# A change to a kernel

A Trainium2 kernel in raw Bass. Each change is traced through the code before it is run; then its result is given, and at the end why.

## The inputs

From the reference program:

~~~python
D_MODEL = 1024
BATCH = 1
SEQ = 512
DEPTH = 1
CHUNK = 64
EPS = 1e-6
D_MIX = D_MODEL
CONV_K = 4
SSD_HEADS = 8
SSD_HEAD_DIM = 64
SSD_DIM = SSD_HEADS * SSD_HEAD_DIM
SSD_GROUPS = 2
SSD_STATE = 128
SSD_CONV_DIM = SSD_DIM + 2 * SSD_GROUPS * SSD_STATE
ATT_HEADS = 4
ATT_KV_HEADS = 2
ATT_HEAD_DIM = 64
ATT_DIM = ATT_HEADS * ATT_HEAD_DIM
ATT_KV_DIM = ATT_KV_HEADS * ATT_HEAD_DIM
WINDOW = 128
WIN_CHUNKS = WINDOW // CHUNK
GDN_HEADS = 4
GDN_HEAD_K = 64
GDN_HEAD_V = 64
GDN_KDIM = GDN_HEADS * GDN_HEAD_K
GDN_DIM = GDN_HEADS * GDN_HEAD_V
GDN_CONV_DIM = 2 * GDN_KDIM + GDN_DIM
FF = ((8 * D_MODEL // 3 + 255) // 256) * 256
IN_SIZES = (ATT_DIM, ATT_KV_DIM, ATT_KV_DIM,
            SSD_DIM, SSD_CONV_DIM, SSD_HEADS,
            GDN_CONV_DIM, GDN_DIM, GDN_HEADS, GDN_HEADS)
IN_COLS = sum(IN_SIZES)
DEPTH_2 = 2
HEAD_DIM = 64
H_A = 8
KV_RANK = 128
H_IDX = 8
D_IDX = 64
TOPK_MAX = 256
H_B = 8
Q_BLOCK = 128
N_BUCKETS = 32
T5_MAX_DIST = 128
G_C = 8
CHUNK_2 = 128
def setup_inputs(seed=0):
    out = dict(first_inputs(seed))
    for name, value in second_inputs(seed + 1).items():
        if name != "x":
            out[name + "_2"] = value
    return out
def setup_inputs(seed=0):
    import zlib
    import numpy as np
    out = dict(_drawn_inputs(seed))
    spreads = {}
    factors = {'attn_sinks': 7.189, 'ssd_conv_b': 3.073, 'od_sgu_g_2': 8.0, 'od_sgu_b_2': 3.572}
    for name, (base, spread) in spreads.items():
        noise = np.random.default_rng([zlib.crc32(name.encode()), seed]).standard_normal(out[name].shape)
        drawn = base * np.exp(spread * noise) if base else spread * noise
        out[name] = __import__('jax').numpy.asarray(drawn.astype(out[name].dtype))
    for name, factor in factors.items():
        out[name] = (out[name] * factor).astype(out[name].dtype)
    return out
~~~

## The kernel

This version passes the check below. Parts that the changes do not touch are left out, as marked.

~~~python
import math
from contextlib import ExitStack
import numpy as np
import concourse.bass as bass
from concourse import mybir
ALU = mybir.AluOpType
ACT = mybir.ActivationFunctionType
F32 = mybir.dt.float32
F32R = mybir.dt.float32r
AXX = mybir.AxisListType.X
NEG = -1.0e30
TAKEN = -3.0e38
ALPHA = 4.0 ** 0.25
def rng(a, n):
    return list(range(a, a + n))
def weight_plan():
    plan = []
    def feat(name, layer, *tiles):
        cols = [c for t in tiles for c in t]
        plan.append((name, layer, 0, 8, cols))
    def tok(name, layer, cols, kt=8):
        step = min(kt, 2048 // len(cols))
        sizes = [step] * (kt // step)
        if kt % step:
            sizes.insert(max(len(sizes) - 2, 1), kt % step)
        k = 0
        for n in sizes:
            plan.append((name, layer, k, n, cols))
            k += n
# ... lines 30 to 59 left out
    def conv_ffn(layer):
        for m in range(22):
            feat("ffn_w_up_2", layer, rng(128 * m, 128), rng(2816 + 128 * m, 128))
        for h in range(2):
            tok("ffn_w_down_2", layer, rng(512 * h, 512), 22)
# ... lines 65 to 67 left out
    for j in range(4):
        feat(w, 0, rng(1536 + 128 * j, 128), rng(2048 + 128 * j, 128))
    for j in range(2):
        feat(w, 0, rng(1024 + 256 * j, 128), rng(1024 + 256 * j + 128, 128))
    for j in range(2):
        feat(w, 0, rng(256 * j, 128), rng(256 * j + 128, 128))
    for h in range(2):
        tok("od_w_o_2", 0, rng(512 * h, 512))
    conv_ffn(1)
    return plan
def chunk_width(c):
    return c[3] * (256 if c[0] == "gate_up" else len(c[4]))
RATE1 = 1.0
RATE2 = 1.0
COLS = {}
NCOLS = 0
for _n, _w in [("pre_mix", 8), ("pre_ffn", 8), ("ssd_cw", 32), ("ssd_cb", 8), ("gdn_cw", 24), ("gdn_nw", 1),
               ("ln_g", 32), ("ln_b", 32), ("od_cw", 12), ("b_f", 1), ("eps6", 1), ("eps5", 1),
               ("fcw0", 132), ("fcw1", 132)]:
    COLS[_n] = NCOLS
    NCOLS += _w
def build(nc, ins, out, taps=None):
    plan = weight_plan()
    offs = [0]
    for c in plan:
        offs.append(offs[-1] + 128 * chunk_width(c))
    u_dram = nc.dram_tensor("u_scratch", (8, 384), F32, kind="Internal").ap()
    ctx = ExitStack()
    with ctx:
        names = [0]
        base = (nc.sbuf_base + 63) // 64 * 64
        def at(offset, shape, dt=F32):
            names[0] += 1
            return nc.alloc_sbuf_tensor_at(f"t{names[0]}", shape, dt, offset=base + offset)
        class Region:
            def __init__(self, start, end):
                self.at, self.end = start, end
            def __call__(self, shape, dt=F32):
                n = 4
                for s in shape[1:]:
                    n *= s
                n = (n + 63) // 64 * 64
                assert self.at + n <= self.end, (self.at, n, self.end)
                t = at(self.at, shape, dt)
                self.at += n
                return t
        TOP = nc.sbuf_usable_end - base
        R0 = Region(0, TOP)
        raw = [R0([128, 2048]) for _ in range(2)]
        wH = [R0([128, 2048], F32R) for _ in range(2)]
        wL = [R0([128, 2048], F32R) for _ in range(2)]
# ... lines 119 to 122 left out
        U = R0([128, 128])
        ones = R0([128, 128])
# ... lines 125 to 128 left out
        BIG = R0.at
        ps = [ctx.enter_context(nc.psum_tensor(f"ps{i}", [128, 512], F32)) for i in range(8)]
        bank = [[] for _ in range(8)]
        def take(*ids):
            r = []
            for i in ids:
                r += bank[i]
                bank[i] = []
            return r
        def put(i, *toks):
            bank[i] = bank[i] + list(toks)
        sems = {}
        def sem(name):
            sems[name] = ctx.enter_context(nc.semaphore(name))
            return name
        class Queue:
            def __init__(self, name):
                self.sem, self.n, self.items = sem("s_" + name), 0, []
            def add(self, fn, after, sig=True):
                if sig:
                    self.n += 1
                self.items.append((list(after), fn, sig))
                return (self.sem, self.n) if sig else None
            def emit(self, eng):
                seen = {}
                for after, fn, sig in self.items:
                    for t in after:
                        if t is not None and seen.get(t[0], 0) < t[1]:
                            eng.wait_ge(sems[t[0]], t[1])
                            seen[t[0]] = t[1]
                    i = fn(eng)
                    if sig is True:
                        i.then_inc(sems[self.sem], 1)
                    elif sig:
                        i.then_inc(sems[sig], 16)
        PE, VE, SE, GE, SP = Queue("pe"), Queue("ve"), Queue("se"), Queue("ge"), Queue("sp")
        ndma = [0]
        def dma(dst, src, after=(), name=None, count=1, q=SP):
            if name is None:
                ndma[0] += 1
                name = sem(f"d{ndma[0]}")
            q.items.append((list(after), lambda e: e.dma_start(dst, src), name))
            return (name, 16 * count)
        def mm(o, l, r, start, stop, after=(), sig=False):
            return PE.add(lambda e: e.matmul(o, l, r, start=start, stop=stop), after, sig)
        def tr(o, i, after=(), sig=False):
            n = i.shape[0]
            return PE.add(lambda e: e.transpose(o, i, ident[0:n, 0:n]), after, sig)
        def act(o, i, f, after=(), bias=None, scale=None, accum=None):
            kw = {}
            if bias is not None:
                kw["bias"] = bias
            if scale is not None:
                kw["scale"] = scale
            if accum is not None:
                kw["accum_out"] = accum
            return SE.add(lambda e: e.activation(o, i, f, **kw), after)
        def cpa(o, i, after=()):
            return act(o, i, ACT.Copy, after)
        def tt(o, a, b, op, after=(), q=VE):
            return q.add(lambda e: e.tensor_tensor(o, a, b, op), after)
        def ts(o, a, s1, s2, op0, op1=ALU.bypass, after=(), q=VE):
            if s2 is None:
                return q.add(lambda e: e.tensor_scalar(o, a, s1, None, op0), after)
            return q.add(lambda e: e.tensor_scalar(o, a, s1, s2, op0, op1), after)
        def stt(o, a, s, b, op0, op1, after=()):
            return VE.add(lambda e: e.scalar_tensor_tensor(o, a, s, b, op0, op1), after)
        def cpv(o, i, after=(), q=VE):
            return q.add(lambda e: e.tensor_copy(o, i), after)
        def rec(o, i, after=()):
            return VE.add(lambda e: e.reciprocal(o, i), after)
        def red(o, i, op, after=(), negate=None):
            return VE.add(lambda e: e.tensor_reduce(o, i, AXX, op, negate=negate), after)
        def mset(o, v, after=(), q=VE):
            return q.add(lambda e: e.memset(o, v), after)
        def tap(name, ap, after):
            if name == "chain":
                if taps is not None and "log" in taps: taps["log"].append((ap, after))
                return
            if taps is not None and name in taps:
                d = dma(taps[name], ap, after)
                for q in (PE, VE, SE, GE, SP):
                    q.items.append(([d], lambda e: None, False))
        def col(name, j=0):
            return cols[:, COLS[name] + j:COLS[name] + j + 1]
        d_cols = dma(cols[:, :], ins["cols"])
        d_x = [dma(x[:, i, :], ins["x"][0, 128 * i:128 * i + 128, :]) for i in range(4)]
        d_id = dma(ident[:, :], ins["ident"])
        d_U = dma(U[:, :], ins["triu"])
        d_brow = dma(brow[:, 0:48], ins["brow"].partition_broadcast(128).rearrange("p a n -> p (a n)"))
        t_ones = mset(ones[:, :], 1.0)
        raw_free = [[], []]
        hl_free = [[], []]
        landed = {}
        halves = {}
        w_sem = [sem("d_w0"), sem("d_w1")]
        def load(c):
            if c >= len(plan):
                return
            n = chunk_width(plan[c])
            r = c % 2
            src = ins["wbig"][offs[c]:offs[c + 1]].rearrange("(p n) -> p n", p=128)
            landed[c] = dma(raw[r][:, 0:n], src, raw_free[r], w_sem[r], c // 2 + 1)
        def split(c, q=VE):
            if c >= len(plan) or c in halves:
                return
            n = chunk_width(plan[c])
            r = c % 2
            a = act(wH[r][:, 0:n], raw[r][:, 0:n], ACT.Copy, [landed[c]] + hl_free[r])
            b = tt(wL[r][:, 0:n], raw[r][:, 0:n], wH[r][:, 0:n].bitcast(F32), ALU.subtract, [landed[c], a] + hl_free[r], q=q)
            raw_free[r] = [b]
            halves[c] = [a, b]
            load(c + 2)
        load(0)
        load(1)
        chunk = [0]
        def weights(j=0):
            split(chunk[0])
            split(chunk[0] + 1)
            c = chunk[0] + j
            n = chunk_width(plan[c])
            r = c % 2
            k = plan[c][3]
            return (c, wH[r][:, 0:n].rearrange("p (k c) -> p k c", k=k),
                    wL[r][:, 0:n].rearrange("p (k c) -> p k c", k=k), halves[c])
        def weights_done(tok):
            hl_free[chunk[0] % 2] = [tok]
            chunk[0] += 1
        def need(ready, k, tiles):
            if isinstance(ready, dict):
                return [t for i in tiles for t in ready[i, k // 4]]
            return ready[k]
        class Background:
            def __init__(self):
                self.chains, self.rate, self.credit, self.turn = [], 0.0, 0.0, 0
            def add(self, chain, rate=None):
                self.chains.append(chain)
                if rate is not None:
                    self.rate = rate
            def advance(self):
                c = self.chains[self.turn % len(self.chains)]
                for _ in c:
                    tap("chain", c.__name__, len(PE.items))
                    self.turn += 1
                    return
                self.chains.remove(c)
            def step(self):
                self.credit += self.rate
                while self.credit >= 1 and self.chains:
                    self.credit -= 1
                    self.advance()
                if not self.chains:
                    self.credit = 0.0
            def finish(self):
                while self.chains:
                    self.advance()
        bg = Background()
        def feat_chunk(ready, banks, use):
            c, H, L, w = weights()
            nt = plan_cols(c) // 128
            for t in range(nt):
                b = banks[t]
                s = slice(128 * t, 128 * t + 128)
                after = w + take(b)
                for k in range(8):
                    mm(ps[b][:, :], H[:, k, s], hH[:, k, :], k == 0, False, after + need(ready, k, range(4)))
                    after = []
                    mm(ps[b][:, :], H[:, k, s], hL[:, k, :], False, False)
                    m = mm(ps[b][:, :], L[:, k, s], hH[:, k, :], False, k == 7, (), k == 7)
                    if k % 2 == 1 and k < 7:
                        bg.step()
                if t == nt - 1:
                    weights_done(m)
                use(t, b, m)
                bg.step()
            return m
        def plan_cols(c):
            return 256 if plan[c][0] == "gate_up" else len(plan[c][4])
        def feat_lead(ready, banks, use, between):
            parts = [weights(0), weights(1)]
# ... lines 309 to 326 left out
        def tok_group(lH, lL, kt, ready, banks, use, tail=False, between={}):
            k0 = 0
            while k0 < kt:
                parts = [weights()]
                nk, n = plan[chunk[0]][3], len(plan[chunk[0]][4])
                at_k = [k0, k0 + nk]
                two = tail and k0 + nk < kt and k0 + nk + plan[chunk[0] + 1][3] == kt
                if two:
                    parts.append(weights(1))
                k_end = k0 + sum(plan[p[0]][3] for p in parts)
                for i in range(4):
                    b = banks[i]
                    s = slice(128 * i, 128 * i + 128)
                    for j, (c, H, L, w) in enumerate(parts):
                        after = w + (take(b) if at_k[j] == 0 else [])
                        nk = plan[c][3]
                        for k in range(nk):
                            kk = at_k[j] + k
                            mm(ps[b][:, 0:n], lH[:, kk, s], H[:, k, :], kk == 0, False, after + need(ready, kk, (i,)))
                            after = []
                            mm(ps[b][:, 0:n], lH[:, kk, s], L[:, k, :], False, False)
                            m = mm(ps[b][:, 0:n], lL[:, kk, s], H[:, k, :], False, kk == kt - 1, (), k == nk - 1)
                            if k % 4 == 3 and k < nk - 1:
                                bg.step()
                        if i == 3:
                            weights_done(m)
                            if two and j == 0:
                                split(c + 2, GE)
                        if j == len(parts) - 1 and k_end == kt:
                            use(i, b, m)
                        if k_end == kt and (i, j) in between:
                            between[i, j]()
                        bg.step()
                k0 = k_end
            return m
        def split_ht(k, src, after, free, cs=slice(0, 512), gain=None):
            if gain is None:
                a = act(hH[:, k, cs], src, ACT.Copy, after + free)
                b = tt(hL[:, k, cs], src, hH[:, k, cs].bitcast(F32), ALU.subtract, [a] + after + free)
            else:
                a = act(hH[:, k, cs], src, ACT.Identity, after + free, scale=gain)
                b = stt(hL[:, k, cs], src, gain, hH[:, k, cs].bitcast(F32), ALU.mult, ALU.subtract, [a] + after + free)
            return [a, b]
        def row(slot, j, after=()):
            return dma(rows[slot][:, :], ins["rows"][j:j + 1, :].partition_broadcast(128).rearrange("p a n -> p (a n)"), after)
        def turn(i, src, toks, free, ready):
            for j in range(2):
                b = ((0, 1), (2, 4), (5, 6), (3, 7))[i][j]
                after = take(b) + toks + [d_id]
                for k in range(4):
                    m = tr(ps[b][:, 128 * k:128 * k + 128], src[:, 512 * j + 128 * k:512 * j + 128 * k + 128], after, k == 3)
                    after = []
                ready[i, j] = split_ht(slice(4 * j, 4 * j + 4), ps[b][:, :].rearrange("p (k n) -> p k n", k=4), [m], free,
                                       slice(128 * i, 128 * i + 128))
                put(b, *ready[i, j])
        def rms_scale(i, o, src, toks, gain, free, junk, at_):
            a = act(junk, src, ACT.Square, toks + free, accum=st[:, at_ + i:at_ + 1 + i])
            a = act(st[:, at_ + 4 + i:at_ + 5 + i], st[:, at_ + i:at_ + 1 + i], ACT.Sqrt, [a, d_cols], bias=col("eps6"), scale=1.0 / 1024)
            a = rec(st[:, at_ + 8 + i:at_ + 9 + i], st[:, at_ + 4 + i:at_ + 5 + i], [a])
            return stt(o, src, st[:, at_ + 8 + i:at_ + 9 + i], rows[gain[0]][:, :], ALU.mult, ALU.mult, [a, gain[1]])
        R = Region(BIG, TOP)
        GD = R.at
        xn = R([128, 4, 1024])
        R = Region(GD + 30720, TOP)
# ... lines 391 to 404 left out
        AS = R.at
        R = Region(AS, TOP)
# ... lines 407 to 410 left out
        S = R([128, 4, 256])
        PT = R([128, 8, 128])
        sx = R([128, 5, 4])
        R = Region(GD, GD + 6144)
# ... lines 415 to 426 left out
        tk = {}
        def small_use(i, b, m):
            a1 = cpa(vtm[:, i, :], ps[b][:, 0:128], [m])
            a2 = cpa(sm[:, i, :], ps[b][:, 128:144], [m])
            a3 = act(gz[:, i, :], ps[b][:, 144:400], ACT.Silu, [m])
            put(b, a1, a2, a3)
            tk["v", i], tk["sm", i], tk["gz", i] = a1, a2, a3
# ... lines 434 to 438 left out
        def conv4(b, m, o, w, bias):
            j = n_conv[0] % 4
            n_conv[0] += 1
            y = y_tmp[j]
            p = ps[b]
            a = act(y, p[:, :], ACT.Identity, [m, d_cols] + y_free[j], scale=cols[:, w + 3:w + 4])
            for d in range(1, 4):
                a = stt(y[:, d:512], p[:, 0:512 - d], cols[:, w + 3 - d:w + 4 - d], y[:, d:512], ALU.mult, ALU.add, [a])
            put(b, a)
            kw = {} if bias is None else {"bias": bias}
            a = act(o[:, :], y, ACT.Silu, [a], **kw)
            y_free[j] = [a]
            return a
        def v3(t, n=12):
            return t.rearrange("p (i h) -> p i h", h=n)
# ... lines 454 to 558 left out
        def h64(t):
            return t.rearrange("p (h d) -> p h d", d=64)
        def bc64(t):
            return t.unsqueeze(2).broadcast_to([128, 8, 64])
        R = Region(AS, TOP)
# ... lines 564 to 567 left out
        SM = R([128, 2, 128])
# ... lines 569 to 656 left out
        def hd(t):
            return t.rearrange("p i (h d) -> p i h d", h=2)
        def bcg(t):
            return t.unsqueeze(3).broadcast_to([128, 4, 2, 64])
        def q4v(t):
            return t.rearrange("p (n c) -> p n c", n=4)
        def delta(p, og, start, b0, b1, b2, b3):
            R = Region(GD, GD + 30720)
# ... lines 665 to 667 left out
            QK = R([128, 8, 128])
# ... lines 669 to 676 left out
            R = Region(two, three)
            AT = R([128, 8, 128])
            XT = R([128, 8, 128])
# ... lines 680 to 684 left out
            R = Region(three, GD + 30720)
            X = R([128, 8, 128])
# ... lines 687 to 875 left out
            t = tt(hd(og[:, :, :]), hd(og[:, :, :]), bcg(rsn[:, :, 0, :]), ALU.mult, [t])
            t = tt(og[:, :, :], og[:, :, :], gz[:, :, 128 * p:128 * p + 128], ALU.mult, [t] + [tk["gz", i] for i in range(4)], q=GE)
            tk["og", p] = [t]
            tk["gd", p] = [t, mo]
            yield
        def delta_chain():
            yield from delta(0, og0, xn_done, 2, 3, 4, 5)
            yield from delta(1, og1, tk["gd", 0], 2, 3, 4, 5)
        def short_chain():
            yield from steps()
            while "k" not in tk or "g0 read" not in tk:
                yield
            yield from attention(6, 7)
            yield from state_space(6, 7)
        tiles = [("g", 0), ("g", 1), ("g", 2), "qA", "qB", "k", ("g", 3), ("g", 4), ("g", 5)]
        tiles += [("x", j) for j in (4, 5, 6, 7, 0, 1, 2, 3)]
        def in_use(first):
            def use(t, b, m):
                n = tiles[first + t]
                if n == "qA" or n == "qB":
                    q = qT[0 if n == "qA" else 1]
                    a = act(q[:, :], ps[b][:, :], ACT.Copy, [m], scale=0.125)
                    put(b, a)
                elif n == "k":
                    a = cpa(kT[:, :], ps[b][:, :], [m])
                    put(b, a)
                elif n[0] == "x":
                    a = conv4(b, m, xT[n[1]], COLS["ssd_cw"] + 4 * n[1], col("ssd_cb", n[1]))
                else:
                    kind, pair = n[1] % 3, n[1] // 3
                    a = conv4(b, m, gT[n[1]], COLS["gdn_cw"] + 4 * (2 * kind + pair), None)
                tk[n] = a
            return use
        bg.add(short_chain(), RATE1)
        bg.add(delta_chain())
        for j in range(0, 17, 2):
            feat_chunk(hT, [0, 1], in_use(j))
        def z_use(half):
            def use(i, b, m):
                a = act(zs[:, i, 256 * half:256 * half + 256], ps[b][:, 0:256], ACT.Silu, [m])
                put(b, a)
                tk["z", i, half] = a
            return use
        for half in range(2):
            e = tok_group(hH, hL, 8, hT, [0, 1, 0, 1], z_use(half))
        ht_free = [e]
        bg.finish()
        mixed = [[] for _ in range(8)]
        R = Region(GD, GD + 30720)
        nwr = R([128, 512])
        sq = R([128, 512])
        gend = tk["gd", 1]
        d_nwr = dma(nwr[:, :], ins["ssd_nw"].partition_broadcast(128).rearrange("p a n -> p (a n)"), gend)
        u = None
        y_toks = []
        for i in range(4):
            y = yall[:, i, :]
            t = tt(y, y, zs[:, i, :], ALU.mult, [tk["y"][i], tk["z", i, 0], tk["z", i, 1]])
            y_toks.append(t)
            for g in range(2):
# ... lines 936 to 965 left out
        def rms_residual(kt, lH, lL, ready, row_j, tmp, junk, free, then, between, middle=None):
# ... lines 967 to 969 left out
            def square(i, h, b, m):
                at_ = 16 + 2 * i + h
                sq_[i, h] = (b, act(junk, ps[b][:, :], ACT.Square, [m, last_sq[0]] + free, accum=st[:, at_:at_ + 1]))
                last_sq[0] = sq_[i, h][1]
# ... lines 974 to 993 left out
        R = Region(BIG, TOP)
# ... lines 995 to 1002 left out
        d2 = dma(rb[:, :], ins["rel_bias_2"], gdn_end)
        d_u = []
        def bias_table():
            m = mm(ps[7][0:8, 0:384], rb[:, :], oneh[:, :], True, True, take(7) + [d1, d2], True)
            a = cpa(uu[:, :], ps[7][0:8, 0:384], [m] + gdn_end)
            put(7, a)
            d_u.append(dma(u_dram, uu[:, :], [a]))
        hT, t_rms, done = {}, {}, {}
        def ffn_norm(i, t, m):
            done[i] = m
            t_rms[i] = rms_scale(i, xn[:, i, :], x[:, i, :], t, (1, d_g), gdn_end + ([t_rms[i - 1]] if i else []), junk[0][:, :], 0)
        def turn_xn(i):
            return lambda: turn(i, xn[:, i, :], [t_rms[i]], [done[i]], hT)
        def both(f, g):
            f()
            g()
# ... lines 1019 to 1021 left out
        R = Region(BIG, TOP)
        aH = R([128, 22, 512], F32R)
        aL = R([128, 22, 512], F32R)
        TMP = R.at
# ... lines 1026 to 1044 left out
        def last_turn():
            turn_xn(3)()
            a_free.append((PE.sem, PE.n))
            a_free.extend(t_rms.values())
            a_free.extend(t for u in xt for t in u)
            for f in f_free:
                f.extend(a_free)
# ... lines 1052 to 1058 left out
        def keep(i, t, m):
            xtk[i], done[i] = t, m
        def turn_x(i):
            return lambda: turn(i, x[:, i, :], xtk[i], [done[i]], hT)
        xt, last = rms_residual(22, aH, aL, atoks, 1, tmp, junk[:, :], ft_end, keep,
                                {(3, 0): lambda: both(turn_x(0), turn_x(1)), (3, 1): turn_x(2)})
        tap("x2", x[:, :, :], [t for u in xt for t in u])
        x_end = [t for u in xt for t in u]
        prev = [last] + x_end
        R = Region(BIG, TOP)
# ... lines 1069 to 1076 left out
        QB = R([66, 8, 512])
        KB = R([66, 8, 512])
        vb = R([128, 4, 512])
        near = R([128, 8, 256])
        CM = R([128, 512])
        selm = R([128, 1152])
        wuk = R([128, 4, 128])
        wuv = R([128, 8, 64])
        anti = R([128, 128])
        oh31 = R([32, 4])
        rb2 = R([32, 8])
        C0 = R.at
        cf = R([8, 2, 512])
        obT = R([128, 4, 512])
        sco = R([128, 512])
        Pt = [R([128, 512]) for _ in range(2)]
        m8 = R([128, 8])
        sx2 = R([128, 6, 4])
        d_CM = dma(CM[:, :], ins["causal"], prev)
        d_wuk = dma(wuk[:, :, :], ins["wuk"].rearrange("p (a r) -> p a r", a=4), prev)
        d_wuv = dma(wuv[:, :, :], ins["wuv"].rearrange("p (a r) -> p a r", a=8), prev)
        d_anti = dma(anti[:, :], ins["anti"], prev)
        d_oh = dma(oh31[:, 0:1], ins["oh31"], prev)
        d_rb = dma(rb2[:, :], ins["rel_bias_2"], prev)
        toep = bass.AP(u_dram.tensor, 0, [[1, 128], [384, 8], [1, 256]])
        d_near = dma(near[:, :, :], toep, prev + d_u)
        def small2(i, b, m):
            a1 = cpa(ckv[:, i, :], ps[b][:, 0:128], [m] + prev)
            a2 = act(widx[:, i, :], ps[b][:, 128:136], ACT.Copy, [m] + prev, scale=8.0 ** -0.5)
            a3 = cpa(fin[:, i, :], ps[b][:, 136:144], [m] + prev)
            put(b, a1, a2, a3)
            tk["ckv", i], tk["widx", i], tk["fin", i] = a1, a2, a3
        tok_group(hH, hL, 8, hT, [0, 1, 2, 3], small2, True, {(1, 0): turn_x(3)})
        def gates():
            after = take(7) + [d_id]
            for i in range(4):
                m = tr(ps[7][0:8, 128 * i:128 * i + 128], fin[:, i, :], after + [tk["fin", i]], i == 3)
                after = []
            f0, f1 = cf[:, 0, :], cf[:, 1, :]
            w0, w1, w2 = (rows[j // 2][0:8, 512 * (j % 2):512 * (j % 2) + 512] for j in range(3))
            t = ts(f0, ps[7][0:8, :], cols[0:8, COLS["b_f"]:COLS["b_f"] + 1], -1.0, ALU.add, ALU.mult, [m, d_cols] + prev)
            put(7, t)
            a = stt(w0, f0, -1.0, f0, ALU.mult, ALU.max, [t] + prev)
            a = act(w0, w0, ACT.Exp, [a], scale=-1.0)
            b = ts(w1, w0, 1.0, None, ALU.add, after=[a])
            c = act(w2, w1, ACT.Ln, [b])
            yield
            b = ts(w1, w1, -1.0, 1e-30, ALU.add, ALU.max, [b, c])
            d = rec(f1, w1, [b])
            d = tt(f1, f1, w2, ALU.mult, [d, c])
            d = tt(f1, f1, w0, ALU.mult, [d])
            b = ts(w1, w1, 1e-30, None, ALU.is_equal, after=[d])
            b = tt(w1, w1, w0, ALU.mult, [b])
            d = tt(f1, f1, w1, ALU.add, [d, b])
            d = stt(f1, f0, 0.0, f1, ALU.max, ALU.add, [d])
            yield
            b = mset(w1, 1.0, [b])
            d = VE.add(lambda e: e.tensor_tensor_scan(f0, w1, f1, 0.0, ALU.mult, ALU.add), [d, b])
            d2 = ts(f1, f0, -1.0, None, ALU.mult, after=[d])
            tk["gates"] = [d2, c]
            a = mset(QB[64:66, :, :], 1.0, prev + [(GE.sem, GE.n)], q=GE)
            b = mset(KB[64:66, :, :], 1.0, prev + [a], q=GE)
            tk["dq"] = dma(QB[65:66, :, :], f1, [a, d2])
            tk["dk"] = dma(KB[64:65, :, :], f0, [b, d])
            yield
        sel_at = [0, 0, 256, 640]
        t_sel = [d_CM, None, None, None]
        def index():
            while ("ki" not in tk) or ("dk" not in tk):
                yield
            rel = [at(C0 + 2048 * j, [128, 512]) for j in range(2)]
            rel_free = [[tk["dq"], tk["dk"]], [tk["dq"], tk["dk"]]]
            done = []
            n_r = 0
            for i in range(1, 4):
                n = 128 * (i + 1)
                acc = None
                for h in range(8):
                    r = n_r % 2
                    s = slice(64 * (h % 2), 64 * (h % 2) + 64)
                    m = mm(ps[7][:, 0:n], qiT[h // 2][s, 128 * i:128 * i + 128], kiT[s, 0:n], True, True,
                           take(7) + [tk["qi", h // 2], tk["ki"]], True)
                    a = act(rel[r][:, 0:n], ps[7][:, 0:n], ACT.Relu, [m] + rel_free[r])
                    put(7, a)
                    prior = CM[:, 512 - n:512] if h == 0 else sco[:, 0:n]
                    acc = stt(sco[:, 0:n], rel[r][:, 0:n], widx[:, i, h:h + 1], prior, ALU.mult, ALU.add,
                              [a, tk["widx", i], d_CM] + (prev + done if h == 0 else [acc]))
                    rel_free[r] = [acc]
                    n_r += 1
                    yield
                t = acc
                for q in range(16):
                    t = VE.add(lambda e, n=n: e.max(m8[:, :], sco[:, 0:n]), [t])
                    t = VE.add(lambda e, n=n: e.match_replace(sco[:, 0:n], m8[:, :], sco[:, 0:n], TAKEN), [t])
                    yield
                t = ts(selm[:, sel_at[i]:sel_at[i] + n], sco[:, 0:n], TAKEN / 2, NEG, ALU.is_gt, ALU.mult, [t] + prev)
                done = [t]
                t_sel[i] = t
            tk["index"] = [t]
            yield
        Pt_free = [list(prev), list(prev)]
        def units(todo, slots, slot_free, look, scores, product, out, there=lambda h: True):
            NS = len(slots)
# ... lines 1180 to 1193 left out
            def second(n):
                h, i = todo[n]
                w = 128 * (i + 1)
                s, p, b = n % NS, n % 2, 4 + n % 2
                after = take(b) + [soft[n]]
                for j in range(i + 1):
                    m = tr(ps[b][:, 128 * j:128 * j + 128], slots[s][:, 128 * j:128 * j + 128], after, j == i)
                    after = []
                slot_free[s] = [m]
                turned[n] = cpa(Pt[p][:, 0:w], ps[b][:, 0:w], [m] + Pt_free[p])
                put(b, turned[n])
            def third(n):
                h, i = todo[n]
                p = n % 2
                after = [turned[n]]
                for j in range(i + 1):
                    o, l, more = product(h, i, j)
                    m = mm(o, l, Pt[p][:, 128 * j:128 * j + 128], j == 0, j == i, after + more, j == i)
                    after = []
                Pt_free[p] = [m]
                if i == 3:
                    out(h, m)
            N = len(todo)
            for n in range(-look, N):
                if n + look < N:
                    while not there(todo[n + look][0]):
                        yield
                    first(n + look)
                    yield
                if 0 <= n + 1 < N:
                    second(n + 1)
                    yield
                if n >= 0:
                    third(n)
                    yield
        def scores_b(h, i, b):
            w = 128 * (i + 1)
            m = mm(ps[b][:, 0:w], QB[:, h, 128 * i:128 * i + 128], KB[:, h, 0:w], True, True,
                   take(b) + [tk["QB", h], tk["KB", h], tk["dq"], tk["dk"]], True)
            return m, CM[:, 512 - w:512], [d_CM]
        def product_b(h, i, j):
            r = slice(64 * (h % 2), 64 * (h % 2) + 64)
            return (ps[6][r, 128 * i:128 * i + 128], vb[:, j, 64 * h:64 * h + 64],
                    [tk["vb", j, h // 4]] + (take(6) if i == 0 and j == 0 and h % 2 == 0 else []))
        def out_b(h, m):
            if h % 2 == 1:
                tk["ob", h // 2] = cpa(obT[:, h // 2, :], ps[6][:, :], [m] + prev)
                put(6, tk["ob", h // 2])
        rows4 = [rows[j // 2][:, 512 * (j % 2):512 * (j % 2) + 512] for j in range(4)]
        rows_free = [None] * 4
        def forget_attention():
            while "dk" not in tk:
                yield
            for j in range(4):
                rows_free[j] = prev + tk["gates"]
            todo = [(h, i) for h in range(8) for i in range(4)]
            for _ in units(todo, rows4, rows_free, 3, scores_b, product_b, out_b,
                           lambda h: ("QB", h) in tk and ("KB", h) in tk and "dk" in tk):
                yield
        def evac2(name, dst, scale=None):
            def use(b, m):
                tk[name] = act(dst[:, :], ps[b][:, :], ACT.Copy, [m] + prev, scale=scale)
                put(b, tk[name])
            return use
        def evac_heads(name, dst, j, scale=None):
            def use(b, m):
                for h in range(2):
                    o, i = dst[0:64, 2 * j + h, :], ps[b][64 * h:64 * h + 64, :]
                    if h == 0:
                        t = act(o, i, ACT.Copy, [m] + prev, scale=scale)
                    else:
                        t = ts(o, i, 1.0 if scale is None else scale, None, ALU.mult, after=[m] + prev)
                    tk[name, 2 * j + h] = t
                    put(b, t)
            return use
        def two(a, b):
            feat_chunk(hT, [0, 1], lambda t, bk, m: (a, b)[t](bk, m))
        bg.add(gates(), RATE2)
        bg.add(index())
        for j in range(2):
            two(evac2(("qi", 2 * j), qiT[2 * j], 0.125), evac2(("qi", 2 * j + 1), qiT[2 * j + 1], 0.125))
        two(evac2("ckvT", ckvT), evac2("ki", kiT))
        for half in range(2):
            def vb_use(i, b, m, half=half):
                tk["vb", i, half] = cpa(vb[:, i, 256 * half:256 * half + 256], ps[b][:, 0:256], [m] + prev)
                put(b, tk["vb", i, half])
            tok_group(hH, hL, 8, hT, [0, 1, 0, 1], vb_use)
        bg.add(forget_attention())
        for j in range(4):
            two(evac_heads("QB", QB, j, 0.125), evac_heads("KB", KB, j))
        for j in range(2):
            two(evac2(("qa", 2 * j), qaT[2 * j]), evac2(("qa", 2 * j + 1), qaT[2 * j + 1]))
        ht_free = [(PE.sem, PE.n)]
        bg.finish()
        tap("selm", selm[:, :], t_sel)
        mixed = [[] for _ in range(8)]
        for j in range(4):
            mixed[4 + j] = split_ht(4 + j, obT[:, j, :], [tk["ob", j]], ht_free)
        RQ = Region(Q0, Q0 + 8192)
        ql = [RQ([128, 512]) for _ in range(2)]
        oa = [RQ([128, 512]) for _ in range(2)]
        ql_free = [list(tk["index"]) for _ in range(2)]
        oa_free = [list(tk["index"]) for _ in range(2)]
        ql_tok = {}
        def latent(h):
            r = slice(64 * (h % 2), 64 * (h % 2) + 64)
            m = mm(ps[0][:, :], wuk[r, h // 2, :], qaT[h // 2][r, :], True, True, take(0) + [d_wuk, tk["qa", h // 2]], True)
            ql_tok[h] = act(ql[h % 2][:, :], ps[0][:, :], ACT.Copy, [m] + ql_free[h % 2], scale=0.125)
            put(0, ql_tok[h])
        def scores_a(h, i, b):
            w = 128 * (i + 1)
            if i == 0 and h == 0:
                latent(0)
            if i == 3 and h < 7:
                latent(h + 1)
            mm(ps[b][:, 0:w], ql[h % 2][:, 128 * i:128 * i + 128], ckvT[:, 0:w], True, False, take(b) + [ql_tok[h], tk["ckvT"]])
# ... lines 1310 to 1319 left out
        def product_a(h, i, j):
            return ps[6][:, 128 * i:128 * i + 128], ckv[:, j, :], [tk["ckv", j]] + (take(6) if i == 0 and j == 0 else [])
        def out_a(h, m):
            r = slice(64 * (h % 2), 64 * (h % 2) + 64)
            t = cpa(oa[h % 2][:, :], ps[6][:, :], [m] + oa_free[h % 2])
            put(6, t)
            ob = 7 if (h // 2) % 2 else 1
            m = mm(ps[ob][r, :], wuv[:, h, :], oa[h % 2][:, :], True, True, [t, d_wuv] + (take(ob) if h % 2 == 0 else []), True)
            oa_free[h % 2] = [m]
            if h % 2 == 1:
                mixed[h // 2] = split_ht(h // 2, ps[ob][:, :], [m], ht_free)
                put(ob, *mixed[h // 2])
        todo = [(h, i) for h in range(8) for i in range(4)]
        slots = rows4 + [at(C0 + 2048 * j, [128, 512])[:, :] for j in range(2)]
        for _ in units(todo, slots, rows_free + [tk["index"], tk["index"]], 4, scores_a, product_a, out_a):
# ... lines 1335 to 1342 left out
            def half(i, h, b, m):
                xv = x[:, i, 512 * h:512 * h + 512]
                t = stt(xv, xv, ALPHA, ps[b][:, :], ALU.mult, ALU.add, [m] + x_end)
                put(b, t)
                at_ = 12 * i + 6 * h
                toks[i].append(VE.add(lambda e: e.bn_stats(st[:, at_:at_ + 6], xv), [t]))
            def use(i, b, m):
                done[i] = m
                half(i, 1, b, m)
                mv, sd, rs = st[:, 48 + 2 * i:50 + 2 * i], st[:, 56 + i:57 + i], st[:, 60 + i:61 + i]
                sl = st[:, 12 * i:12 * i + 12].rearrange("p (h c) -> p h c", h=2)
                a = VE.add(lambda e: e.bn_aggr(mv, sl), toks[i])
                s = act(sd, mv[:, 1:2], ACT.Sqrt, [a, d_cols], bias=col("eps5"))
                a = stt(x[:, i, :], x[:, i, :], mv[:, 0:1], rows[0][:, :], ALU.subtract, ALU.mult, [a, r_g])
                s = rec(rs, sd, [s])
                xt[i] = [stt(x[:, i, :], x[:, i, :], rs, rows[1][:, :], ALU.mult, ALU.add, [a, s, r_b])]
                if store is not None:
                    store(i, xt[i])
            def turn_x(i):
                return lambda: turn(i, x[:, i, :], xt[i], [done[i]], hT)
# ... lines 1363 to 1369 left out
        def conv_ffn(layer, hT, turn3, big_free):
            R = Region(BIG, TOP)
# ... lines 1372 to 1405 left out
        prev = [last]
        R = Region(BIG, TOP)
# ... lines 1408 to 1421 left out
        def v_use(i, b, m):
            tk["v", i] = act(v1[:, i, :], ps[b][:, :], ACT.Gelu_apprx_tanh, [m] + prev)
            put(b, tk["v", i])
# ... lines 1425 to 1461 left out
        def gb_use(jj):
            def use(t, b, m):
                j = jj + t
                tk["od", j] = tt(od[j][:, :], yc[j][:, :], ps[b][:, :], ALU.mult, [m, tk["yc", j]] + prev)
                put(b, tk["od", j])
            return use
        for j in range(0, 4, 2):
            feat_chunk(hT, [4 + j, 5 + j], gb_use(j))
        def u_use(jj):
            def use(t, b, m):
                j = jj + t
                tk["u", j] = act(uT[j][:, :], ps[b][:, :], ACT.Gelu_apprx_tanh, [m] + prev)
                put(b, tk["u", j])
            return use
# ... lines 1476 to 1499 left out
        def store(i, t):
            stores.append(dma(out[0, 128 * i:128 * i + 128, :], x[:, i, :], t))
        ln_stage(3, 22, aH, aL, atoks, False, store)
        SP.items.append((stores + d_u, lambda e: None, False))
        tap("chain", "end", len(PE.items))
        block = ctx.enter_context(nc.Block())
        @block.sync
        def _(e):
            SP.emit(e)
        @block.gpsimd
        def _(e):
            GE.emit(e)
        @block.scalar
        def _(e):
            SE.emit(e)
        @block.vector
        def _(e):
            VE.emit(e)
        @block.tensor
        def _(e):
            PE.emit(e)
def PE_tok(q):
    return (q.sem, q.n)
def shape_constants():
    f = np.float32
    i, j = np.arange(128)[:, None], np.arange(128)[None, :]
    out = {"ident": np.eye(128, dtype=f), "anti": np.eye(128, dtype=f)[::-1], "triu": (i <= j).astype(f)}
    r, c = np.arange(128)[:, None], np.arange(256)[None, :]
    ok = ((c // 64) >= (r // 64)) & ((c // 64) <= (r // 64) + 2)
    dist = np.abs(r + 128 - c)
    out["abias"] = np.concatenate([np.where(ok, -(2.0 ** (-8.0 * h / 4)) * dist, NEG) for h in range(1, 5)], axis=1).astype(f)
    levels = [((i // b) % 2 == 1) & ((j // b) == (i // b) - 1) for b in (1, 2, 4, 8, 16, 32, 64)]
    out["levels"] = np.concatenate([levels[0].T] + levels[1:], axis=1).astype(f)
    out["causal"] = np.where(384 + i - np.arange(512)[None, :] >= 0, 0.0, NEG).astype(f)
    n = np.maximum(255 - np.arange(384), 0)
    large = 16 + (np.log(np.maximum(n, 1) / 16) / math.log(128 / 16) * 16).astype(np.int64)
    bucket = np.where(n < 16, n, np.minimum(large, 31))
    out["oneh"] = (np.arange(32)[:, None] == bucket[None, :]).astype(f)
    out["oh31"] = (np.arange(32)[:, None] == 31).astype(f)
    return out
def kernel(**inputs):
    import concourse.bacc as bacc
    from concourse.bass_utils import run_bass_kernel_spmd
    a = {k: np.asarray(v) for k, v in inputs.items()}
    chunks = []
    for name, layer, k0, nk, cols in weight_plan():
        if name == "gate_up":
            w = np.concatenate([a[n][0][:, 128 * cols:128 * cols + 128] for n in ("ffn_w_gate", "ffn_w_up")], axis=1)
        else:
            w = a[name][layer][128 * k0:128 * (k0 + nk)]
            if cols == rng(cols[0], len(cols)):
                w = w[:, cols[0]:cols[0] + len(cols)]
            else:
                w = w[:, np.array(cols)]
        chunks.append(w.reshape(nk, 128, -1).transpose(1, 0, 2).reshape(-1))
    arrays = {"wbig": np.concatenate(chunks), "x": a["x"], "rel_bias_2": a["rel_bias_2"]}
    def tiles(v):
        return v.reshape(-1, 128).T
    def taps_(w):
        k, n = w.shape
        return w.reshape(k, n // 128, 128).transpose(2, 1, 0).reshape(128, -1)
    eps = np.full((128, 1), 1e-6, np.float32), np.full((128, 1), 1e-5, np.float32)
    bf = np.concatenate([a["ev_b_f_2"][0], np.zeros(120, np.float32)])[:, None]
    parts = [tiles(a["pre_mix_norm"][0]), tiles(a["pre_ffn_norm"][0]), taps_(a["ssd_conv_w"][0]), tiles(a["ssd_conv_b"][0]),
             taps_(a["gdn_conv_w"][0]), np.concatenate([a["gdn_norm_w"][0]] * 2)[:, None],
             tiles(a["ln_g_2"].reshape(-1)), tiles(a["ln_b_2"].reshape(-1)), taps_(a["od_conv_w_2"][0]), bf, *eps,
             taps_(a["ffn_conv_w_2"][0]), taps_(a["ffn_conv_w_2"][1])]
    arrays["cols"] = np.ascontiguousarray(np.concatenate(parts, axis=1))
    arrays["rows"] = np.concatenate([a["post_mix_norm"], a["post_ffn_norm"], a["ln_g_2"].reshape(4, 1024), a["ln_b_2"].reshape(4, 1024),
                                     a["pre_mix_norm"], a["pre_ffn_norm"]], axis=0)
    arrays["brow"] = np.concatenate([a["ssd_dt_bias"][0], a["gdn_dt_bias"][0], a["ssd_A_log"][0], a["gdn_A_log"][0],
                                     a["attn_sinks"][0], a["ssd_D"][0], np.zeros(12, np.float32)])[None, :]
    arrays["ssd_nw"] = a["ssd_norm_w"]
    arrays["wuk"] = np.ascontiguousarray(a["ev_w_uk_2"][0].reshape(4, 2, 128, 64).transpose(1, 3, 0, 2).reshape(128, 512))
    arrays["wuv"] = np.ascontiguousarray(a["ev_w_uv_2"][0].transpose(1, 0, 2).reshape(128, 512))
    arrays["sgg"] = a["od_sgu_g_2"].reshape(1, 512)
    arrays["sgw"] = np.ascontiguousarray(a["od_sgu_w_2"][0].transpose(2, 0, 1).reshape(128, 1024))
    arrays["sgb"] = a["od_sgu_b_2"].reshape(1, 1024)
    arrays.update(shape_constants())
    arrays = {k: np.ascontiguousarray(v) for k, v in arrays.items()}
    nc = bacc.Bacc("TRN2", target_bir_lowering=False, num_devices=1)
    ins = {k: nc.dram_tensor("in_" + k, v.shape, mybir.dt.from_np(v.dtype), kind="ExternalInput").ap() for k, v in arrays.items()}
    out = nc.dram_tensor("out_0", (1, 512, 1024), F32, kind="ExternalOutput").ap()
    build(nc, ins, out)
    r = run_bass_kernel_spmd(nc, [{"in_" + k: v for k, v in arrays.items()}], core_ids=[0])
    return r.results[0]["out_0"]
~~~

## The check

Each version is built for the chip and then run in the instruction-level simulator with its race detector on. The run must end, and the outputs must be finite and agree with the reference within bounds. A version can fail by a data race, a semaphore race, a deadlock, NaN or inf, wrong values, a read of memory that it has not written, or a refusal by the build. The simulator fills memory that was never written with NaN and refuses most reads of bytes that still belong to an earlier tile. The race detector takes semaphore waits and drains, with what follows from them, as order. Queue order serves between TensorE's matmuls and transposes, except in the row-tile case below; on another engine it does not order a compute instruction's write after an earlier compute instruction's read, whatever the distance. It also counts as data races, when nothing orders them, two engines on one PSUM bank and 32-partition quadrant, reads included; two matmuls from different row tiles of one tiling mode into one bank and quadrant; and two Pool instructions in which different Q7 cores both read or both write the same 16 partitions, the cores being counted from each operand's start partition. A wait on an engine's compute instruction covers its earlier compute instructions. Most reads of SBUF or PSUM bytes last written under another tensor's name are refused, padding included.

## Change 1, to the kernel above

~~~diff
--- before.py
+++ after.py
@@ -77,8 +77,10 @@
     return plan
 def chunk_width(c):
     return c[3] * (256 if c[0] == "gate_up" else len(c[4]))
-RATE1 = 1.0
-RATE2 = 1.0
+RATE_S = 0.5
+RATE_D = 0.5
+RATE_I = 0.5
+RATE_F = 0.5
 COLS = {}
 NCOLS = 0
 for _n, _w in [("pre_mix", 8), ("pre_ffn", 8), ("ssd_cw", 32), ("ssd_cb", 8), ("gdn_cw", 24), ("gdn_nw", 1),
@@ -229,13 +231,14 @@
             r = c % 2
             src = ins["wbig"][offs[c]:offs[c + 1]].rearrange("(p n) -> p n", p=128)
             landed[c] = dma(raw[r][:, 0:n], src, raw_free[r], w_sem[r], c // 2 + 1)
-        def split(c, q=VE):
+        split_by = [VE]
+        def split(c, q=None):
             if c >= len(plan) or c in halves:
                 return
             n = chunk_width(plan[c])
             r = c % 2
             a = act(wH[r][:, 0:n], raw[r][:, 0:n], ACT.Copy, [landed[c]] + hl_free[r])
-            b = tt(wL[r][:, 0:n], raw[r][:, 0:n], wH[r][:, 0:n].bitcast(F32), ALU.subtract, [landed[c], a] + hl_free[r], q=q)
+            b = tt(wL[r][:, 0:n], raw[r][:, 0:n], wH[r][:, 0:n].bitcast(F32), ALU.subtract, [landed[c], a] + hl_free[r], q=q or split_by[0])
             raw_free[r] = [b]
             halves[c] = [a, b]
             load(c + 2)
@@ -260,28 +263,24 @@
             return ready[k]
         class Background:
             def __init__(self):
-                self.chains, self.rate, self.credit, self.turn = [], 0.0, 0.0, 0
-            def add(self, chain, rate=None):
-                self.chains.append(chain)
-                if rate is not None:
-                    self.rate = rate
-            def advance(self):
-                c = self.chains[self.turn % len(self.chains)]
-                for _ in c:
-                    tap("chain", c.__name__, len(PE.items))
-                    self.turn += 1
+                self.chains = []
+            def add(self, chain, rate):
+                self.chains.append([chain, rate, 0.0])
+            def advance(self, c):
+                for _ in c[0]:
+                    tap("chain", c[0].__name__, len(PE.items))
                     return
                 self.chains.remove(c)
             def step(self):
-                self.credit += self.rate
-                while self.credit >= 1 and self.chains:
-                    self.credit -= 1
-                    self.advance()
-                if not self.chains:
-                    self.credit = 0.0
+                for c in list(self.chains):
+                    c[2] += c[1]
+                    while c[2] >= 1 and c in self.chains:
+                        c[2] -= 1
+                        self.advance(c)
             def finish(self):
                 while self.chains:
-                    self.advance()
+                    for c in list(self.chains):
+                        self.advance(c)
         bg = Background()
         def feat_chunk(ready, banks, use):
             c, H, L, w = weights()
@@ -906,8 +905,9 @@
                     a = conv4(b, m, gT[n[1]], COLS["gdn_cw"] + 4 * (2 * kind + pair), None)
                 tk[n] = a
             return use
-        bg.add(short_chain(), RATE1)
-        bg.add(delta_chain())
+        split_by[0] = GE
+        bg.add(short_chain(), RATE_S)
+        bg.add(delta_chain(), RATE_D)
         for j in range(0, 17, 2):
             feat_chunk(hT, [0, 1], in_use(j))
         def z_use(half):
@@ -920,6 +920,7 @@
             e = tok_group(hH, hL, 8, hT, [0, 1, 0, 1], z_use(half))
         ht_free = [e]
         bg.finish()
+        split_by[0] = VE
         mixed = [[] for _ in range(8)]
         R = Region(GD, GD + 30720)
         nwr = R([128, 512])
@@ -1268,8 +1269,9 @@
             return use
         def two(a, b):
             feat_chunk(hT, [0, 1], lambda t, bk, m: (a, b)[t](bk, m))
-        bg.add(gates(), RATE2)
-        bg.add(index())
+        split_by[0] = GE
+        bg.add(gates(), 0.5)
+        bg.add(index(), RATE_I)
         for j in range(2):
             two(evac2(("qi", 2 * j), qiT[2 * j], 0.125), evac2(("qi", 2 * j + 1), qiT[2 * j + 1], 0.125))
         two(evac2("ckvT", ckvT), evac2("ki", kiT))
@@ -1278,13 +1280,14 @@
                 tk["vb", i, half] = cpa(vb[:, i, 256 * half:256 * half + 256], ps[b][:, 0:256], [m] + prev)
                 put(b, tk["vb", i, half])
             tok_group(hH, hL, 8, hT, [0, 1, 0, 1], vb_use)
-        bg.add(forget_attention())
+        bg.add(forget_attention(), RATE_F)
         for j in range(4):
             two(evac_heads("QB", QB, j, 0.125), evac_heads("KB", KB, j))
         for j in range(2):
             two(evac2(("qa", 2 * j), qaT[2 * j]), evac2(("qa", 2 * j + 1), qaT[2 * j + 1]))
         ht_free = [(PE.sem, PE.n)]
         bg.finish()
+        split_by[0] = VE
         tap("selm", selm[:, :], t_sel)
         mixed = [[] for _ in range(8)]
         for j in range(4):
~~~

### Trace

1. The diff, hunk by hunk.
- Constants: `RATE1`/`RATE2` (1.0) become four rates of 0.5.
- `split`: the default queue of the `wL` subtract becomes `split_by[0]`. It touches `raw[r]`, `wH[r]`, `wL[r]`, `raw_free`, `halves`, `s_ve`, `s_ge`.
- `Background`: one credit per chain replaces the shared round-robin, so the emission order changes.
- Region one: `split_by[0] = GE` before `short_chain`/`delta_chain`, back to VE after `finish`.
- Region two: the same around `gates`, `index`, `forget_attention` (banks 7, 6, 4, 5; `QB`, `KB`, `rows`).

2. Is the subtract legal on GpSimd? Its operands are `wL` (F32R, SBUF), `raw` (F32, SBUF) and `wH.bitcast(F32)` (SBUF), so no PSUM is involved. The printed `split(c + 2, GE)` in `tok_group` emits this same instruction with these tensors. The expression `q or split_by[0]` is evaluated when `tt` is called. `Queue` defines no `__len__`, so an explicit GE stays truthy. The operands are acceptable.

3. Data ordering of the moved subtract, with slot r = c % 2.
- Chunk c: `a` (SE) waits on `landed[c]` and `hl_free[r]`. `b` waits on `landed[c]`, `a` and `hl_free[r]`, the last matmul that read slot r.
- `raw_free[r] = [b]` now holds `("s_ge", n)`, and `load(c + 2)` waits on it. Since `b` waited on `a`, both readers of `raw[r]` have finished before the DMA overwrites it.
- The PE waits on `halves[c] = [a, b]` through `after = w + take(b)`.
- `w_sem[r]` targets `16 * (c // 2 + 1)`. Only one load per slot is in flight, because load c+2 follows `b` of chunk c, which followed `landed[c]`.
The token carries its queue's semaphore name, so every edge survives the move.

4. Which waits were implied by the VE queue? `emit` drops a wait only if `seen` already covers it on the same engine. A VE instruction that waited on a matmul token still learns of `b` through that matmul. No printed VE line reads `wL`. A VE wait formerly standing behind a split's wait on `landed[c]` or `hl_free` now carries less implied order. Of the printed VE consumers, `conv4`, `index` and `evac_heads` each name in `after` their producers or an instruction that waited for them.

5. Pool against Pool. The Trainium skill, GPSIMD Engine Reference, warns that consecutive Pool instructions are not a barrier between Q7 cores. The detector flags different cores both reading or both writing the same 16 partitions.
- Split c touches slot r on partitions 0-127 from start 0, so core k handles 16k..16k+15.
- Splits c and c+1 use different tensors with the same core mapping. Split c+2 is ordered after split c by `hl_free[r]`, the matmul that waited on `b`.
- The GE multiply in `delta`, `tt(og, og, gz...)`, also starts at partition 0 over 128 partitions.
No printed pair maps two cores onto one partition group without a wait, apart from the memsets, which come next.

6. The memsets in `gates`: `mset(QB[64:66, :, :], 1.0, prev + [(GE.sem, GE.n)], q=GE)` starts at partition 64, so core 0 writes partitions 64-65.
- A split writes `wL` partitions 64-79 with core 4.
- Earlier GE work is covered by the wait on `(GE.sem, GE.n)`, which now includes every split emitted so far. The KB memset waits on `a`.
- The next GE split waits on `landed`, its SE copy and `hl_free`, not on the memset.
- That pair writes different bytes: `QB`/`KB` lie above `BIG`, `wL` lies below it. Whether the detector counts partition groups across disjoint tensors is not shown, and the Trainium skill speaks only of reading bytes another core wrote.
This remains a possible fault, not a certain one.

7. Emission pacing, region one. Old scheme: one advance per step, alternating, so short moved on steps 1, 3, 5 and delta on 2, 4, 6. New scheme: each credit reaches 1.0 on even steps, so both move on steps 2, 4, 6, short first. Each chain's n-th advance comes at the same step or one step later than before. Any `tk` entry read without polling is therefore present. When one chain ends, the other keeps 0.5 instead of 1.0 and more work falls to `finish`, which is also later. The chains use separate banks: 6, 7 for short, 2-5 for delta, 0, 1 for the main path. The bodies of `steps`, `attention`, `state_space` and most of `delta` are left out.

8. Region two by hand. `feat_chunk` gives 4 steps per tile (k = 1, 3, 5, then the end), so 8 per chunk.
- `gates` advances on steps 2, 4, 6 and is removed on step 8, all inside chunk `qi0/qi1`. `tk["fin", i]` exists from `small2`.
- Advance 1 takes bank 7 and calls `put(7, t)` before its yield. `tk["dk"]` is set on step 6.
- `tk["ki"]` is set in the third chunk's second `use`, just before step 24. `index` then starts, with `take(7)` returning `t`. All `tk["qi", ...]` exist by step 16.
- `forget_attention` is added after both `vb` groups, so `tk["vb", j, h // 4]` and `tk["gates"]` exist. `there(h)` polls for `QB`/`KB`.
- Formerly `index` ran at 1.0 while alone; now it runs at 0.5. It needs about 3 × 24 = 72 advances, and the rest completes in `finish`. Outside the chains that set them, `tk["index"]` and `tk["ob", j]` are read only after `finish`.
- `index` uses bank 7, while `second`/`third` use 4, 5, 6. The bank chosen by `first` is left out. The two chains already interleaved through `take`/`put`, and `index` pairs these within one advance.
No printed key is missing and no printed bank is taken without its tokens.

9. List mechanics. `c in self.chains` and `remove(c)` compare lists whose first element is a generator. Generators compare by identity, so the right entry is found. `finish` advances every chain each round, so a polling chain cannot starve its partner and the loop terminates.

10. Deadlock? Every token names an instruction emitted earlier in Python order, and each queue emits in that order, so the waits form no cycle.
- In `weights`, `split(chunk[0] + 1)` waits on `hl_free` from chunk−1's last matmul, already emitted.
- With `tail=True`, the explicit GE argument still applies.
- The GE self-wait `(GE.sem, GE.n)` targets a count reached by earlier GE instructions, each incrementing `s_ge` by 1.
The number of semaphores and the SBUF layout are unchanged.

11. Values. The same fp32 subtract is written to an F32R tensor, and only the instruction order between independent chains moves.

12. Weighing. No fault is certain on the printed lines. Two are possible: the Pool rule between the memsets at partition 64 and the following split (disjoint bytes), and an order in left-out chain code that leaned on VE queue position. The riskiest new access is the GE read of `raw[r]` and write of `wL[r]`. It is closed by `[landed[c], a] + hl_free[r]` on the way in, and by `raw_free[r] = [b]` and `halves[c] = [a, b]` on the way out. The forecast is a pass, with a data race as the likeliest alternative.

Verdict before the run: it passes the check (chance of passing: 70 in 100).

### Result

The version failed with a data race.

~~~text
RaceCondition: Serialization hazard (Pool instruction with Q7 core 0 writing SBUF partitions 64-79 then Pool instruction with Q7 core 4 writing SBUF partitions 64-79): the earlier instruction is Pool instruction #92 and engine Pool is only synchronized with Pool instructions through #91 when the current instruction issues; two Q7 cores both reading, or both writing, the same 16 SBUF partitions at the same time can corrupt data and hang the Pool engine (seen on trn2 hardware). Make the Pool engine wait for the earlier instruction's completion before it issues the current one.
Earlier instruction:
I-890 :  PL Memset wait:S[s_ge]>=86 out=[dt.float32@t138_186_set+262144:[[4096, 2], [1, 4096]]] mode=Const constant=1065353216  update:S[s_ge]++1
Current instruction:
I-894 :  PL TensorTensor wait:S[s_pe]>=369 out=[dt.float32r@t5_53_set:[[2048, 128], [1, 2048]]] in=[dt.float32@t1_49_set:[[2048, 128], [1, 2048]], dt.float32@t3_51_set:[[2048, 128], [1, 2048]]] op=AluOpType.subtract  update:S[s_ge]++1
~~~

## Trying a fix

Step 6 named this pair. Pool #92 is the `KB` memset: it waits for `s_ge` 86, the `QB` memset `a`, and core 0 writes partitions 64-79. I-894 is a split's `wL` subtract, with core 4 there; its `s_pe` 369 wait leaves #92 uncovered. Disjoint bytes do not excuse it.

~~~diff
--- before.py
+++ after.py
@@ -239,5 +239,7 @@
             r = c % 2
             a = act(wH[r][:, 0:n], raw[r][:, 0:n], ACT.Copy, [landed[c]] + hl_free[r])
-            b = tt(wL[r][:, 0:n], raw[r][:, 0:n], wH[r][:, 0:n].bitcast(F32), ALU.subtract, [landed[c], a] + hl_free[r], q=q or split_by[0])
+            q = q or split_by[0]
+            own = [(GE.sem, GE.n)] if q is GE else []
+            b = tt(wL[r][:, 0:n], raw[r][:, 0:n], wH[r][:, 0:n].bitcast(F32), ALU.subtract, [landed[c], a] + hl_free[r] + own, q=q)
             raw_free[r] = [b]
             halves[c] = [a, b]
~~~

Each GpSimd subtract now waits for the last signalled Pool instruction, so the one after the `KB` memset waits for it; explicit `GE` splits are covered too. The token names work already queued, so no cycle arises, and a count of 0 emits nothing. No space or semaphore is added. The remaining risk is a hidden race later in region two, in left-out chain code that leaned on the Vector queue's former split waits. Chance of passing: 80 in 100.

The patched version passed the check.

The run confirms that the added Pool wait closes the reported race and that no later fault appears in the check; the patched version was not run on a chip. It cures the fault but adds more order than needed: the message names one pair, the second memset and the subtract after it, while `own` makes each `GE` subtract wait for all Pool work queued before it, also where the same core serves the same partitions in both. Other Pool work of the chains is in left-out lines, so the print does not show that no other pair needed a wait. Whether a wait there alone would pass was not tested.

## Why change 1 failed

The check's text decides the case: different Q7 cores writing the same 16 partitions race unless a wait or an explicit drain stands between them, whatever bytes they touch. Before the change these splits ran on VE, and later Pool work likely stood behind `scores_b`, which waits on `tk["dk"]`. On trn2 such a meeting has been seen to corrupt data and hang the engine; whether it happens depends on timing.

The trace in hindsight. Step 6 found the pair and the missing wait, then let it go: "Whether the detector counts partition groups across disjoint tensors is not shown". The check's rule was printed and speaks only of "the same 16 partitions". Step 5 had restated it. The wait `(GE.sem, GE.n)` on the `QB` memset was a second sign: it orders that memset after earlier Pool work on unrelated tensors. The same guard was missing before the next split once splits moved to GE.

Step 12's "No fault is certain on the printed lines" was therefore false, since no token supplied the edge. Its account of the GE read of `raw[r]` and write of `wL[r]` as closed was wrong as well: steps 3 and 5 had shown those accesses to be ordered against the other users of the same bytes, while the write of `wL[r]` had no wait against the memset. The counts of step 8 hold. The other suspicion, an order that leaned on the VE queue, concerns lines that the patch leaves unchanged, and the patched version passed the check.

To carry over. When an instruction moves onto the Pool queue, list the Pool instructions before and after it that no wait orders against it, and work out from each operand's start partition which core covers each group of 16 partitions. Two different cores that both write, or both read, one group need a wait or an explicit drain between them even when the tensors are disjoint.
